# A change to a kernel

A Trainium2 kernel in Tile. Each change is traced through the code before it is run; then its result is given, and at the end why.

## The inputs

From the reference program:

~~~python
D_MODEL = 1024
BATCH = 1
SEQ = 256
DEPTH = 1
DEC_BATCH = 8
DEC_SEQ = 4
PAST_LEN = 1024
PAGE_SIZE = 128
D_PLE = 256
A_GROUPS = 4
A_WIDTH = 128
A_CHUNK = 128
A_DIM = A_GROUPS * A_WIDTH
B_HEADS = 8
B_HEAD_DIM = 64
B_DIM = B_HEADS * B_HEAD_DIM
MOBA_BLOCK = 256
MOBA_TOPK = 3
Q_BLOCK = 64
D_FF = 4 * D_MODEL
IN_DIM = 2 * A_DIM + 3 * B_DIM
EPS = 1e-6
kernel_name = "hymba_gmlp_moba_decode_step"
_drawn_inputs = setup_inputs
def setup_inputs(seed: int = 0) -> dict:
    key = jax.random.key(seed)
    ks = jax.random.split(key, 24)
    n_pages = PAST_LEN // PAGE_SIZE
    n_used = DEC_BATCH * n_pages
    n_pool = n_used + (n_used + 3) // 4
    f32 = jnp.float32
    nrm = lambda k, shp, sc: jax.random.normal(k, shp, f32) * sc
    gain = lambda k, shp: 1.0 + 0.05 * jax.random.normal(k, shp, f32)
    page_table = jax.random.permutation(ks[6], n_pool)[:n_used].reshape(DEC_BATCH, n_pages).astype(jnp.int32)
    return {
        "x_prompt": nrm(ks[0], (BATCH, SEQ, D_MODEL), 1.0),
        "x_sample": nrm(ks[1], (DEC_BATCH, DEC_SEQ, D_MODEL), 1.0),
        "p_prompt": nrm(ks[2], (DEPTH, BATCH, SEQ, D_PLE), 1.0),
        "p_sample": nrm(ks[3], (DEPTH, DEC_BATCH, DEC_SEQ, D_PLE), 1.0),
        "cache_k": nrm(ks[4], (DEPTH, n_pool, PAGE_SIZE, B_HEADS, B_HEAD_DIM), 1.0),
        "cache_v": nrm(ks[5], (DEPTH, n_pool, PAGE_SIZE, B_HEADS, B_HEAD_DIM), 1.0),
        "page_table": page_table,
        "ln1": gain(ks[7], (DEPTH, D_MODEL)),
        "w_in": nrm(ks[8], (DEPTH, D_MODEL, IN_DIM), D_MODEL ** -0.5),
        "a_v_norm": gain(ks[9], (DEPTH, A_GROUPS, A_WIDTH)),
        "a_ws": nrm(ks[10], (DEPTH, A_GROUPS, A_CHUNK, A_CHUNK), A_CHUNK ** -0.5),
        "a_bs": gain(ks[11], (DEPTH, A_GROUPS, A_CHUNK)),
        "q_norm": gain(ks[12], (DEPTH, B_HEAD_DIM)),
        "k_norm": gain(ks[13], (DEPTH, B_HEAD_DIM)),
        "w_out": nrm(ks[14], (DEPTH, A_DIM + B_DIM, D_MODEL), (A_DIM + B_DIM) ** -0.5),
        "ln2": gain(ks[15], (DEPTH, D_MODEL)),
        "w_up": nrm(ks[16], (DEPTH, D_MODEL, D_FF), D_MODEL ** -0.5),
        "w_down": nrm(ks[17], (DEPTH, D_FF, D_MODEL), D_FF ** -0.5),
        "ln3": gain(ks[18], (DEPTH, D_MODEL)),
        "w_ple_gate": nrm(ks[19], (DEPTH, D_MODEL, D_MODEL), D_MODEL ** -0.5),
        "w_ple_proj": nrm(ks[20], (DEPTH, D_PLE, D_MODEL), D_PLE ** -0.5),
        "ple_norm": gain(ks[21], (DEPTH, D_MODEL)),
    }
def setup_inputs(seed=0):
    import zlib
    import numpy as np
    out = dict(_drawn_inputs(seed))
    spreads = {}
    factors = {'a_bs': 2.705, 'q_norm': 8.0, 'ln3': 8.0, 'ple_norm': 3.587}
    for name, (base, spread) in spreads.items():
        noise = np.random.default_rng([zlib.crc32(name.encode()), seed]).standard_normal(out[name].shape)
        drawn = base * np.exp(spread * noise) if base else spread * noise
        out[name] = __import__('jax').numpy.asarray(drawn.astype(out[name].dtype))
    for name, factor in factors.items():
        out[name] = (out[name] * factor).astype(out[name].dtype)
    return out
~~~

## The kernel

This version passes the check below. Lines that stand in the diff are not repeated here, as marked.

~~~python
from contextlib import ExitStack
import concourse.bass as bass
import concourse.tile as tile
from concourse import mybir
from concourse._compat import with_exitstack
F32 = mybir.dt.float32
F32R = mybir.dt.float32r
I32 = mybir.dt.int32
AF = mybir.ActivationFunctionType
OP = mybir.AluOpType
AX = mybir.AxisListType
N = 288
NP = 256
NS = 32
D = 1024
EPS = 1e-6
SCALE = 0.125
NEG = -1e30
NRAW = 4
NHI = 3
# ... lines 21 to 38 stand in the diff
                     y_o, k_o, vp_o, vs_o, s_o):
    nc = tc.nc
    pe, act, dve, pool, sp = nc.tensor, nc.scalar, nc.vector, nc.gpsimd, nc.sync
    sb = ctx.enter_context(tc.tile_pool(name="sb", bufs=1))
    ps = ctx.enter_context(tc.tile_pool(name="ps", bufs=1, space=bass.MemoryType.PSUM))
    uid = [0]
    def stile(shape, tag, bufs=1, dt=F32):
        uid[0] += 1
        return sb.tile(shape, dt, name=f"{tag}_{uid[0]}", tag=tag, bufs=bufs)
    def ptile(tag, bufs):
        uid[0] += 1
        return ps.tile([128, 512], F32, name=f"{tag}_{uid[0]}", tag=tag, bufs=bufs)
    def mm_ps():
        return ptile("mm", 3)
    def misc_ps():
        return ptile("misc", 3)
    def s_ps():
        return ptile("S", 2)
    def tmp():
# ... lines 58 to 70 stand in the diff
    first = stile([128, 1], "first")
    act.activation(first, eps, AF.Abs_reciprocal_sqrt)
    heps = stile([128, 1], "heps")
    dve.memset(heps, -0.5 * EPS)
    ln1 = lambda k: vec_sb[:, k:k + 1]
    ln2 = lambda k: vec_sb[:, 8 + k:9 + k]
    ln3 = lambda k: vec_sb[:, 16 + k:17 + k]
    plen = lambda k: vec_sb[:, 24 + k:25 + k]
    avn = lambda k: vec_sb[:, 32 + k:33 + k]
# ... lines 80 to 161 stand in the diff
        due(1)
        if unit is not None:
# ... lines 164 to 184 stand in the diff
    def split(dh, dl, src, scale=None):
        if scale is None:
            act.activation(dh, src, AF.Copy)
            dve.tensor_tensor(dl, src, dh.bitcast(F32), OP.subtract)
        else:
            act.activation(dh, src, AF.Copy, scale=scale)
# ... lines 191 to 197 stand in the diff
        act.activation(y, ss, AF.Abs_reciprocal_sqrt, bias=eps, scale=1.0 / count)
        act.activation(v, ss, AF.Identity, bias=heps, scale=-0.5 / count)
        act.activation(y2, y, AF.Square)
        return y, v, y2
    def rsqrt_dve(r, y, v, y2):
        dve.tensor_tensor(v, v, y2, OP.mult)
        dve.scalar_tensor_tensor(r, v, 1.5, y, OP.add, OP.mult)
    def g_rstd(name, acc):
        t = rsqrt_act(stat(acc, ones), D)
        yield 0
        st[name] = stile([128, N], "rs", 2)
        rsqrt_dve(st[name], *t)
    st = {}
    def k8(c, A, B, p=None):
        p = mm_ps() if p is None else p
        for k in range(8):
# ... lines 214 to 219 stand in the diff
    load_w(0, 2)
    load_x(act, 1, 2)
    load_x(act, 2, 4)
    load_x(act, 4, 6)
    load_w(1, 2)
    load_w(2, 2)
# ... lines 226 to 231 stand in the diff
    xacc = tmp()
    warm = misc_ps()
    for _ in range(NWARM):
        pe.matmul(warm[:, 0:128], lhsT=ones, rhs=ones, start=True, stop=True)
    qp = [s_ps(), s_ps(), mm_ps(), mm_ps()]
    for c in range(4):
        for i in range(2):
            k = 2 * c + i
            split(Ah[:, k], Al[:, k], h[:, k], ln1(k))
            split_hi(c, 512 * i, 512 * i + 512)
            split_lo(c, 512 * i, 512 * i + 512)
            for j in range(4):
                s = slice(512 * i + 128 * j, 512 * i + 128 * j + 128)
# ... lines 245 to 258 stand in the diff
        st["p"] = [t[:, 2 * N * i:2 * N * i + 2 * N].rearrange("p (k n) -> p k n", k=2) for i in range(2)]
        split(*st["p"], p_sb)
    def u_ple(c, i):
        ph, pl = st["p"]
        ps = []
        for j in range(4):
            p = mm_ps() if j % 2 else misc_ps()
            ps.append(p)
            for k in range(2):
                s = slice(512 * k + 128 * j, 512 * k + 128 * j + 128)
                mm3(p[:, :N], hi[c][:, s], lo[c][:, s], ph[:, k], pl[:, k], k == 0, k == 1)
# ... lines 270 to 286 stand in the diff
        rsqrt_dve(r, *t)
        for m in range(8):
            yield 1
# ... lines 290 to 311 stand in the diff
                src = dst[pp, NP:N].rearrange("p (b q) -> p b q", b=8)
                if hh:
                    act.activation(Qb[pp, j, :, :, 2 * j + hh], src, AF.Copy)
                else:
                    dve.tensor_copy(Qb[pp, j, :, :, 2 * j + hh], src)
# ... lines 317 to 324 stand in the diff
    vn_s = stile([NS, 512], "vns")
    def u_v(c):
        p = k8(c, Ah, Al)
# ... lines 328 to 349 stand in the diff
                r = tmp()
                rsqrt_dve(r, *ts[j % 2])
                dst = st["a"][:, j]
# ... lines 353 to 375 stand in the diff
        pe.matmul(p[:, NP:N], lhsT=an[0:NS, 256:384], rhs=abd_sb[:, g, :], start=True, stop=True)
        yield 1
        Mh, Ml = mix()
        t = tmp()
        dve.tensor_tensor(t[:, :NP].rearrange("p (c t) -> p c t", c=2), p[:, :NP].rearrange("p (c t) -> p c t", c=2),
                          abs_sb[:, g:g + 1, :].to_broadcast([128, 2, 128]), OP.add)
        dve.tensor_tensor(t[:, NP:].rearrange("p (b t) -> p b t", b=8), p[:, NP:N].rearrange("p (b t) -> p b t", b=8),
                          abs_sb[:, g:g + 1, 0:4].to_broadcast([128, 8, 4]), OP.add)
        dve.tensor_tensor(t, t, st["u"][:, g], OP.mult)
# ... lines 385 to 448 stand in the diff
            st[f"S{n // 2}"] = s_ps()
        S = st[f"S{n // 2}"]
        c0 = 256 * (n % 2)
        for j in range(4):
            for b in range(4):
                q0 = 256 * j + 128 * g + 32 * b
# ... lines 455 to 466 stand in the diff
            st["bm"] = stile([128, 5], "bm", 2)
            st["ow"] = stile([128, NS], "ow", 2)
        bs, bm, ow = st["bs"], st["bm"], st["ow"]
        dve.tensor_reduce(bs[:, n:n + 1], S[:, c0:c0 + 256], AX.X, OP.add)
        dve.tensor_reduce(bm[:, n:n + 1], S[:, c0:c0 + 256], AX.X, OP.max)
        if n < 3:
            return
        S0, S1 = st["S0"], st["S1"]
        dve.tensor_tensor(ow, po[:, 0:NS], omask[:, 32 * g:32 * g + 32], OP.add)
        dve.tensor_reduce(bm[:, 4:5], ow, AX.X, OP.max)
        P = stile([128, 4 * N], "T4" if g else "T5")
        s1 = stile([128, 8], "s1", 2)
        w4 = stile([128, 4], "w4", 2)
        b5 = stile([128, 5], "b5", 2)
        dve.tensor_reduce(s1[:, 0:1], bs, AX.X, OP.min)
        dve.scalar_tensor_tensor(w4, bs, s1[:, 0:1], iota, OP.is_le, OP.mult)
        dve.tensor_reduce(s1[:, 1:2], w4, AX.X, OP.max)
        dve.tensor_scalar(b5[:, 0:4], w4, s1[:, 1:2], NEG, op0=OP.is_equal, op1=OP.mult)
        dve.memset(b5[:, 4:5], 0.0)
        dve.tensor_tensor(bm, bm, b5, OP.add)
        dve.tensor_reduce(s1[:, 2:3], bm, AX.X, OP.max)
        dve.tensor_scalar(b5, b5, s1[:, 2:3], SCALE, op0=OP.subtract, op1=OP.mult)
        sm = stile([128, 5], "sm", 2)
        for n in range(4):
            act.activation(P[:, 256 * n:256 * n + 256], (S0, S1)[n // 2][:, 256 * (n % 2):256 * (n % 2) + 256],
                           AF.Exp, bias=b5[:, n:n + 1], scale=SCALE, accum_out=sm[:, n:n + 1])
        act.activation(P[:, 1024:1056], ow, AF.Exp, bias=b5[:, 4:5], scale=SCALE, accum_out=sm[:, 4:5])
        yield 0
        rs = stile([128, 1], "rsum", 2)
# ... lines 496 to 517 stand in the diff
            for b in range(4):
                pe.matmul(st["O"][32 * b:32 * b + 32, :], lhsT=PT[0:NS, 1024 + 32 * b:1056 + 32 * b], rhs=vn_s,
                          start=True, stop=False, tile_position=(0, 32 * b))
        O = st["O"]
        for j in range(2):
            for b in range(4):
                c = 128 * (2 * n + j) + 32 * b
# ... lines 525 to 546 stand in the diff
            p = mm_ps()
            P.append(p)
            for k in range(4):
                s = slice(256 * k + 128 * jj, 256 * k + 128 * jj + 128)
                mm3(p[:, :N], hi[c][:, s], lo[c][:, s], Mh[:, 4 * half + k], Ml[:, 4 * half + k], k == 0, k == 3)
        yield 1
        for jj in range(2):
            m = 2 * i + jj
            dve.tensor_tensor(h[:, m], h[:, m], P[jj][:, :N], OP.add)
            if half:
                if jj == 0:
                    st[f"L{i}"] = stile([128, 4 * N], f"T{i + 1}")
                t = st[f"L{i}"].bitcast(F32R).rearrange("p (k s n) -> p k s n", k=2, s=2)
                residual(m, t[:, jj, 0], t[:, jj, 1], ln2(m))
    def residual(m, dh, dl, g):
        split(dh, dl, h[:, m], g)
        if m == 0:
            st["acc"] = stile([128, N], "acc", 1)
            act.activation(st["acc"], h[:, m], AF.Square)
        else:
# ... lines 567 to 582 stand in the diff
            return in_units[c // 4](c)
        if PLE <= c < PLE + 2:
# ... lines 585 to 606 stand in the diff
            load_p()
        elif op == "s":
            tc.keep_in_program_order(sp.dma_start(s_o, st["a"][:, :, NP:N]))
        elif op == "S":
            for o, t in ((k_o, st["k"]), (vp_o, vn_p), (vs_o, vn_s)):
                tc.keep_in_program_order(sp.dma_start(o, t))
    hid = []
    for s in range(4):
        t = stile([128, 4096], "kv", NKV)
        hid += [t[:, 2 * N * i:2 * N * i + 2 * N] for i in range(7)]
    for nm in ("T5", "T6"):
        t = stile([128, 4 * N], nm)
        hid += [t[:, 2 * N * i:2 * N * i + 2 * N] for i in range(2)]
    hid = [t.bitcast(F32R).rearrange("p (s n) -> p s n", s=2) for t in hid]
    class Parts:
        def __init__(self, s):
            self.s = s
        def __getitem__(self, ix):
            k = ix[1]
            return st[f"L{k // 2}"].bitcast(F32R).rearrange("p (k s n) -> p k s n", k=2, s=2)[:, k % 2, self.s]
    def u_up(c, m):
        if m == 1:
            yield from ()
        p = k8(c, Parts(0), Parts(1))
        yield 2 if m == 0 else 1
        t, r = tmp(), tmp()
        dve.tensor_tensor(t, p, st["r2"], OP.mult)
        dve.scalar_tensor_tensor(r, t, 0.0, t, OP.max, OP.mult)
# ... lines 635 to 642 stand in the diff
            st["dp"] = mm_ps()
        p = st["dp"]
        for k in range(8):
            s = slice(128 * k, 128 * k + 128)
            x = hid[8 * kg + k]
            mm3(p[:, :N], hi[c][:, s], lo[c][:, s], x[:, 0], x[:, 1], kg == 0 and k == 0, kg == 3 and k == 7)
        if kg < 3:
            return
        yield 1
        dve.tensor_tensor(h[:, m], h[:, m], p[:, :N], OP.add)
        residual(m, Gh[:, m], Gl[:, m], ln3(m))
    def u_gate(c, m):
        p = k8(c, Gh, Gl)
        yield 2 if m == 0 else 1
        t = tmp()
        for n in (slice(0, N),) if m < 7 else (slice(0, N // 2), slice(N // 2, N)):
# ... lines 659 to 670 stand in the diff
        wn += 1
    Gh = stile([128, 8, N], "Ah", dt=F32R)
    Gl = stile([128, 8, N], "Al", dt=F32R)
    for m in range(8):
        for kg in range(4):
            step(u_dn(wn, m, kg), wn)
# ... lines 677 to 702 stand in the diff
           ln2, w_up, w_down, ln3, w_ple_gate, w_ple_proj, ple_norm):
    import numpy as np
    import concourse.bacc as _bacc
    from concourse.bass_utils import run_bass_kernel_spmd as _run
    A = lambda a: np.asarray(a)
    x = np.concatenate([A(x_prompt).reshape(NP, D), A(x_sample).reshape(NS, D)])
    p = np.concatenate([A(p_prompt).reshape(NP, 256), A(p_sample).reshape(NS, 256)])
    feat = lambda a: a.T.reshape(-1, 128, N).transpose(1, 0, 2)
    def chunks(m, kt, nf):
        a = A(m)
# ... lines 713 to 719 stand in the diff
        [head[:PLE], chunks(A(w_ple_proj)[0], 2, 512), head[PLE:], chunks(A(w_up)[0], 8, 128),
         chunks(A(w_down)[0], 8, 128), chunks(A(w_ple_gate)[0], 8, 128)])
    kc = A(cache_k)[0].reshape(NPOOL, 128, 4, 2, 64).transpose(0, 3, 4, 2, 1).reshape(NPOOL, 128, 512)
    vc = A(cache_v)[0].reshape(NPOOL, 128, 512)
    c8 = lambda a: A(a).reshape(-1, 128).T
    vec = np.concatenate([c8(ln1), c8(ln2), c8(ln3), c8(ple_norm), A(a_v_norm)[0].T,
                          np.tile(A(q_norm)[0], 2)[:, None], np.tile(A(k_norm)[0], 2)[:, None]], axis=1)
    ws = A(a_ws)[0]
    aws = ws.transpose(2, 0, 1)
    abd = np.zeros((8, 4, 4, 8, 4), np.float32)
    for b in range(8):
        abd[b, :, :, b, :] = ws[:, :4, :4].transpose(2, 0, 1)
    ins = {
        "w": wall, "xT": feat(x), "pT": feat(p), "kT": kc, "vP": vc,
        "pt": A(page_table).reshape(1, 64), "vec": vec, "const": _constants(),
        "aws": aws, "abd": abd.reshape(NS, 4, NS), "abs": A(a_bs)[0],
    }
    ins = {k: np.ascontiguousarray(v) for k, v in ins.items()}
    outs = {"y_o": (128, 8, N), "k_o": (128, 4, N), "vp_o": (128, 2, 512), "vs_o": (NS, 512), "s_o": (128, 4, NS)}
    nc = _bacc.Bacc("TRN2", target_bir_lowering=False, num_devices=1)
    args = [nc.dram_tensor(k, v.shape, mybir.dt.from_np(v.dtype), kind="ExternalInput").ap() for k, v in ins.items()]
    args += [nc.dram_tensor(k, s, F32, kind="ExternalOutput").ap() for k, s in outs.items()]
    with tile.TileContext(nc) as tc:
        tile_decode_step(tc, *args)
    r = _run(nc, [ins], core_ids=[0]).results[0]
    tok = lambda a: np.ascontiguousarray(np.asarray(a).transpose(2, 1, 0).reshape(a.shape[2], -1))
    y, k, s = (tok(r[n]) for n in ("y_o", "k_o", "s_o"))
    vp = np.ascontiguousarray(np.asarray(r["vp_o"]).transpose(1, 0, 2))
    return (y[:NP].reshape(1, NP, D), y[NP:].reshape(8, 4, D),
            k[:NP].reshape(1, 1, NP, 8, 64), vp.reshape(1, 1, NP, 8, 64),
            k[NP:].reshape(1, 8, 4, 8, 64), np.asarray(r["vs_o"]).reshape(1, 8, 4, 8, 64),
            s.reshape(1, 8, 4, 4, 128))
~~~

## The check

Each version is built for the chip and then run in the instruction-level simulator with its race detector on. The run must end, and the outputs must be finite and agree with the reference within bounds. A version can fail by a data race, a semaphore race, a deadlock, NaN or inf, wrong values, a read of memory that it has not written, or a refusal by the build. The simulator fills memory that was never written with NaN and refuses most reads of bytes that still belong to an earlier tile. Tile gives a tile its slot at its first write; tiles of one tag take their slots in the order in which the code first writes them, while other ready work may be reordered; a deadlock over slots is found when the kernel is built.

## Change 1, to the kernel above

~~~diff
--- before.py
+++ after.py
@@ -21,18 +21,10 @@
 NKV = 4
 NTMP = 7
 PLE = 24
-NWARM = 9
-W_HOLD = 24
-PAGE_HOLD = 126
-LEAD = 2
+NWARM = 10
 NPOOL = 80
-QUEUES_START = "ssssssss"
-N_START = 2
-QUEUES = "ssspspsp"
-QUEUES_END = "sapppspa"
 ORDER = (
-    "w w w m T T T w w w w w w w w T w w - w w w T - T G G s T G A G T w T T T A A - A - T w - "
-    "T T w w T T P w S w w w w w"
+    "w r w m w w T w w T w w T w w T w w w T w w T w T T A S G G T A s G G T T T P A w w T A w T w T w T w w w w w"
 ).split()
 @with_exitstack
 def tile_decode_step(ctx: ExitStack, tc: tile.TileContext, w, xT, pT, kT, vP, pt, vec, const, aws, abd, abs_,
@@ -58,13 +50,14 @@
         return stile([128, N], "tmp", NTMP)
     pt_sb = stile([1, 64], "pt", dt=I32)
     vec_sb = stile([128, 38], "vec")
-    cst = stile([128, 604], "const")
+    cst = stile([128, 732], "const")
     aws_sb = stile([128, 4, 128], "aws")
     abd_sb = stile([NS, 4, NS], "abd")
     abs_sb = stile([128, 4, 128], "abs")
     ones = stile([128, 128], "ones")
     eps = stile([128, 1], "eps")
     pool.dma_start(pt_sb, pt)
+    dve.tensor_scalar(pt_sb, pt_sb, NPOOL - 1, 0, op0=OP.min, op1=OP.max)
     sp.dma_start(vec_sb, vec)
     dve.memset(ones, 1.0)
     dve.memset(eps, EPS)
@@ -80,82 +73,85 @@
     qng = vec_sb[:, 36:37]
     kng = vec_sb[:, 37:38]
     ident = cst[:, 0:128]
-    cmask = cst[:, 128:256]
-    blk = cst[:, 256:384]
-    omask = cst[:, 384:448]
-    hmask = cst[:, 448:456]
-    sel = cst[:, 456:472]
-    iota = cst[:, 472:476]
-    tri = cst[:, 476:604]
+    cmask = cst[:, 128:384]
+    blk = cst[:, 384:512]
+    omask = cst[:, 512:576]
+    hmask = cst[:, 576:584]
+    sel = cst[:, 584:600]
+    iota = cst[:, 600:604]
+    tri = cst[:, 604:732]
     h = stile([128, 8, N], "h")
-    e = stile([128, 8, N], "e")
+    early = stile([128, 8 * N], "e")
     Qbd = stile([128, 4 * N], "T6")
     pool.memset(Qbd, 0.0)
     Qb = Qbd[:, :1024].rearrange("p (j b q h) -> p j b q h", j=4, b=8, q=4, h=8)
     NW = w.shape[0]
     raw, hi, lo = {}, {}, {}
     def load_w(c, parts=1):
-        if c >= NW or c in raw:
-            return
         raw[c] = stile([128, 1024], "raw", NRAW)
         n = 1024 // parts
         for i in range(parts):
             sp.dma_start(raw[c][:, n * i:n * i + n], w[c][:, n * i:n * i + n])
     def split_hi(c, a=0, b=1024):
-        if c >= NW:
-            return
         if a == 0:
             hi[c] = stile([128, 1024], "hi", NHI, F32R)
         act.activation(hi[c][:, a:b], raw[c][:, a:b], AF.Copy)
     def split_lo(c, a=0, b=1024):
-        if c >= NW:
-            return
         if a == 0:
             lo[c] = stile([128, 1024], "lo", NHI, F32R)
         dve.tensor_tensor(lo[c][:, a:b], raw[c][:, a:b], hi[c][:, a:b].bitcast(F32), OP.subtract)
-    kvt = {}
-    pace = {"pe": 0.0, "dma": 0.0, "page": 0, "used": 0, "w": 8, "split": 4, "wn": 0}
-    def load_pages(us, tile_needed=-1):
-        pace["pe"] += us
-        while pace["page"] < 128:
-            t, i = divmod(pace["page"], 8)
-            if t >= pace["used"] + NKV or (t > tile_needed and pace["dma"] >= pace["pe"] + LEAD):
+    kvt, pages = {}, {}
+    def load_page(t, i):
+        if i == 0:
+            kvt[t] = stile([128, 4096], "kv", NKV)
+        g, kind, n = t // 8, (t // 4) % 2, t % 4
+        idx = (4 * g + i // 2) * 8 + 2 * n + i % 2
+        if idx // 4 not in pages:
+            pages[idx // 4] = nc.values_load_multi_w_load_instructions(
+                pt_sb[0:1, idx // 4 * 4:idx // 4 * 4 + 4], (sp.engine,), min_val=0, max_val=NPOOL - 1,
+                skip_runtime_bounds_check_because="the table is clamped to the pool on the chip")[1]
+        src = (vP if kind else kT)[bass.ds(pages[idx // 4][idx % 4], 1)].rearrange("o p f -> p (o f)")
+        sp.dma_start(kvt[t][:, 512 * i:512 * (i + 1)], src)
+    loads = []
+    cur = {"load": 0, "used": 0, "split": 4, "wn": 0, "pe": 0.0}
+    def pump():
+        while cur["load"] < len(loads):
+            kind, n, i = loads[cur["load"]]
+            if n >= (cur["split"] + NRAW if kind == "w" else cur["used"] + NKV):
                 return
-            if i == 0:
-                kvt[t] = stile([128, 4096], "kv", NKV)
-            g, kind, n = t // 8, (t // 4) % 2, t % 4
-            b4, j = i // 2, i % 2
-            eng = {"s": sp, "p": pool, "a": act}[(QUEUES_START if t < N_START else QUEUES if t < 13 else QUEUES_END)[i]]
-            idx = (4 * g + b4) * 8 + 2 * n + j
-            page = eng.value_load(pt_sb[0:1, idx:idx + 1], min_val=0, max_val=NPOOL - 1)
-            src = (vP if kind else kT)[bass.ds(page, 1)].rearrange("o p f -> p (o f)")
-            eng.dma_start(kvt[t][:, 512 * i:512 * (i + 1)], src)
-            pace["page"] += 1
-            pace["dma"] += 0.73
+            if kind == "w":
+                load_w(n)
+            else:
+                load_page(n, i)
+            cur["load"] += 1
     pending = []
     def resume(gen):
         r = next(gen, None)
-        if r is not None:
-            pending.append([int(r), 2 if r == 0 else int(2 * r) % 2, gen])
+        if r is None:
+            return
+        if isinstance(r, tuple):
+            pending.append([0, 1, cur["pe"] + r[0], gen])
+        else:
+            pending.append([r, 0 if r else 2, 0.0, gen])
     def due(phase):
         while True:
-            q = next((q for q in pending if q[0] == 0 and q[1] == phase), None)
+            q = next((q for q in pending if q[0] == 0 and q[1] == phase and q[2] <= cur["pe"]), None)
             if q is None:
                 return
             pending.remove(q)
-            resume(q[2])
-    def step(unit=None, weights=None, us=2.95):
+            resume(q[3])
+            if phase == 1:
+                due(2)
+    def step(unit=None, weights=None):
         if weights is not None:
-            pace["wn"] = weights
-            for c in range(pace["split"], weights + 1):
-                load_w(c)
-                split_hi(c)
-                split_lo(c)
-                pace["split"] = c + 1
-        ahead = [c for c in range(pace["split"], pace["wn"] + 3) if c in raw]
+            cur["wn"] = weights
+            while cur["split"] <= weights:
+                split_hi(cur["split"])
+                split_lo(cur["split"])
+                cur["split"] += 1
+        ahead = [c for c in range(cur["split"], cur["wn"] + 3) if c in raw]
         for c in ahead:
             split_hi(c)
-            pace["split"] = c + 1
         for q in pending:
             q[0] = max(q[0] - 1, 0)
         due(0)
@@ -164,21 +160,34 @@
             resume(unit)
         for c in ahead:
             split_lo(c)
-        for c in range(pace["w"], pace["split"] + NRAW):
-            if c in raw or c >= NW:
-                pace["w"] = c + 1
-            elif c < W_HOLD or pace["page"] >= PAGE_HOLD:
-                load_w(c)
-                pace["w"] = c + 1
-                pace["dma"] += 1.46
-            else:
-                break
-        load_pages(us)
+            cur["split"] = c + 1
+        pump()
         due(2)
+    def lacks(*names):
+        return any(done.get(k, 0) < n for k, n in names)
+    def need(*names):
+        while lacks(*names):
+            assert pending, names
+            for q in list(pending):
+                if q in pending:
+                    pending.remove(q)
+                    resume(q[3])
     def drain():
         while pending:
+            for q in pending:
+                q[2] = 0.0
             step()
+    done = {}
+    def finish(name):
+        done[name] = done.get(name, 0) + 1
+    def mm(out, lhsT, rhs, us, **kw):
+        pe.matmul(out, lhsT=lhsT, rhs=rhs, **kw)
+        cur["pe"] += us
+    def tr(out, src, us=0.11):
+        pe.transpose(out, src, ident)
+        cur["pe"] += us
     def mm3(out, wh, wl, xh, xl, start, stop):
+        cur["pe"] += 0.4
         pe.matmul(out, lhsT=wh, rhs=xh, start=start, stop=False)
         pe.matmul(out, lhsT=wh, rhs=xl, start=False, stop=False)
         pe.matmul(out, lhsT=wl, rhs=xh, start=False, stop=stop)
@@ -191,7 +200,7 @@
             dve.scalar_tensor_tensor(dl, src, scale, dh.bitcast(F32), OP.mult, OP.subtract)
     def stat(src, lhsT):
         p = misc_ps()
-        pe.matmul(p[:, :N], lhsT=lhsT, rhs=src, start=True, stop=True)
+        mm(p[:, :N], lhsT, src, 0.49, start=True, stop=True)
         return p[:, :N]
     def rsqrt_act(ss, count):
         y, v, y2 = tmp(), tmp(), tmp()
@@ -214,6 +223,16 @@
             s = slice(128 * k, 128 * k + 128)
             mm3(p[:, :N], hi[c][:, s], lo[c][:, s], A[:, k], B[:, k], k == 0, k == 7)
         return p[:, :N]
+    def plan():
+        wn, kn = 4, 0
+        for op in ORDER:
+            if op == "w":
+                loads.append(("w", wn, 0))
+                wn += 1
+            elif op == "T":
+                loads.extend(("t", kn, i) for i in range(8))
+                kn += 1
+        loads.extend(("w", c, 0) for c in range(wn, NW))
     def load_x(eng, a, b):
         eng.dma_start(h[:, a:b], xT[:, a:b])
     load_x(act, 0, 1)
@@ -226,6 +245,7 @@
     load_w(3, 2)
     load_x(sp, 6, 8)
     sp.dma_start(cst, const)
+    plan()
     Ah = stile([128, 8, N], "Ah", dt=F32R)
     Al = stile([128, 8, N], "Al", dt=F32R)
     sqx = [stile([128, 4, N], "T2"), stile([128, 4, N], "T3")]
@@ -245,14 +265,12 @@
                 mm3(qp[j][:, :N], hi[c][:, s], lo[c][:, s], Ah[:, k], Al[:, k], k == 0, k == 7)
         if c % 2:
             act.activation(sqx[c // 2], h[:, 2 * c - 2:2 * c + 2], AF.Square)
-        load_w(4 + c)
+    pump()
     dve.tensor_tensor(sqx[0], sqx[0], sqx[1], OP.add)
     dve.tensor_tensor(sqx[0][:, 0:2], sqx[0][:, 0:2], sqx[0][:, 2:4], OP.add)
     dve.tensor_tensor(xacc, sqx[0][:, 0], sqx[0][:, 1], OP.add)
-    for _ in g_rstd("r1", xacc):
-        pass
     def load_p():
-        t = stile([128, 4 * N], "T5")
+        t = stile([128, 4 * N], "T1")
         p_sb = t[:, :2 * N].rearrange("p (k n) -> p k n", k=2)
         act.dma_start(p_sb, pT)
         t = stile([128, 4 * N], "T6").bitcast(F32R)
@@ -270,17 +288,21 @@
             if j % 2:
                 if j == 3:
                     yield 1
+                if "e" not in st:
+                    st["e"] = stile([128, 8, N], "e")
+                e = st["e"]
                 for jj in (j - 1, j):
                     act.activation(e[:, 4 * i + jj], ps[jj][:, :N], AF.Copy)
     def g_embed():
         acc = stile([128, N], "acc", 1)
+        e = st["e"]
         act.activation(acc, e[:, 0], AF.Square)
         for m in range(1, 8):
             yield 1
             q = tmp()
             act.activation(q, e[:, m], AF.Square)
             dve.tensor_tensor(acc, acc, q, OP.add)
-        yield 1.5
+        yield (3.0,)
         t = rsqrt_act(stat(acc, ones), D)
         yield 0
         r = stile([128, N], "rs", 2)
@@ -290,22 +312,24 @@
             dve.scalar_tensor_tensor(e[:, m], e[:, m], plen(m), r, OP.mult, OP.mult)
     def in_tile(c, name, tag):
         j = c % 4
+        finish("in")
         if j == 0:
             st[name] = stile([128, 4, N], tag)
         return j, st[name][:, j]
     def u_qk(c, name, tag, g):
-        p = qp[c][:, :N] if c < 4 else k8(c, Ah, Al)
-        yield 1
+        p = qp[c][:, :N] if c < 4 else k8(c, Ah, Al, misc_ps() if c == 5 else None)
+        yield 2 if c == 4 else 1
         j, dst = in_tile(c, name, tag)
         dve.tensor_tensor(dst, p, st["r1"], OP.mult)
         sq = tmp()
         act.activation(sq, dst, AF.Square)
-        yield 2.5 if c in (2, 3) else 1.5
+        yield (2.2,)
         t = rsqrt_act(stat(sq, blk), 64)
         yield 0
         r = tmp()
         rsqrt_dve(r, *t)
         dve.scalar_tensor_tensor(dst, dst, g, r, OP.mult, OP.mult)
+        finish(name)
         if name == "q":
             for hh in range(2):
                 pp = slice(64 * hh, 64 * hh + 64)
@@ -317,8 +341,8 @@
     def nat(src, dst_p, dst_s):
         p = misc_ps()
         for c in range(2):
-            pe.transpose(p[:, 128 * c:128 * c + 128], src[:, 128 * c:128 * c + 128], ident)
-        pe.transpose(p[0:NS, 256:384], src[:, NP:N], ident)
+            tr(p[:, 128 * c:128 * c + 128], src[:, 128 * c:128 * c + 128])
+        tr(p[0:NS, 256:384], src[:, NP:N])
         act.activation(dst_p, p[:, 0:256].rearrange("p (c f) -> p c f", c=2), AF.Copy)
         act.activation(dst_s, p[0:NS, 256:384], AF.Copy)
     vn_p = stile([128, 2, 512], "vnp")
@@ -328,22 +352,23 @@
         yield 1
         j, dst = in_tile(c, "v", "T4")
         dve.tensor_tensor(dst, p, st["r1"], OP.mult)
-        yield 1.5
+        yield (2.0,)
         f = slice(128 * j, 128 * j + 128)
         nat(dst, vn_p[:, :, f], vn_s[:, f])
+        finish("v")
     def u_a(c):
         p = k8(c, Ah, Al)
         yield 1
         j, dst = in_tile(c, "a", "T5")
         dve.tensor_tensor(dst, p, st["r1"], OP.mult)
         act.activation(dst, dst, AF.Gelu_apprx_tanh)
-        sq = stile([128, 384], "PP" if j < 2 else "PPT", 2)[:, :N]
+        sq = early[:, 384 * j:384 * j + N]
         act.activation(sq, dst, AF.Square)
         st[f"sq{j}"] = sq
         if j < 3:
             return
         for i in range(2):
-            yield 1.5
+            yield (2.5,)
             ts = [rsqrt_act(stat(st[f"sq{j}"], ones), 128) for j in (2 * i, 2 * i + 1)]
             yield 0
             for j in (2 * i, 2 * i + 1):
@@ -353,23 +378,27 @@
                 dve.scalar_tensor_tensor(dst, dst, avn(j), r, OP.mult, OP.mult)
         for j in range(4):
             if j % 2 == 0:
-                yield 1.5
-            t = stile([128, 384], "PP" if j < 2 else "PPT", 2)
+                yield (3.0,)
+            t = early[:, 384 * j:384 * j + 384]
             st[f"an{j}"] = t
             nat(st["a"][:, j], t[:, :256].rearrange("p (c f) -> p c f", c=2), t[0:NS, 256:384])
+            finish("a")
     def u_u(c):
         p = k8(c, Ah, Al)
         yield 1
         j, dst = in_tile(c, "u", "T1")
         dve.tensor_tensor(dst, p, st["r1"], OP.mult)
         act.activation(dst, dst, AF.Gelu_apprx_tanh)
+        finish("u")
     def mix():
         if "m" not in st:
             st["m"] = (stile([128, 8, N], "Ah", dt=F32R), stile([128, 8, N], "Al", dt=F32R))
         return st["m"]
     def u_g(g):
+        need(("u", 4), ("a", 4))
         an = st[f"an{g}"]
         p = misc_ps()
+        cur["pe"] += 1.0
         for c in range(2):
             pe.matmul(p[:, 128 * c:128 * c + 128], lhsT=an[:, 128 * c:128 * c + 128], rhs=aws_sb[:, g, :],
                       start=True, stop=True)
@@ -385,64 +414,62 @@
         act.activation(Mh[:, g], t, AF.Copy)
         yield 0
         dve.tensor_tensor(Ml[:, g], t, Mh[:, g].bitcast(F32), OP.subtract)
+        finish("g")
     def u_A(j):
         qn, kn = st["q"], st["k"]
+        need(("q", 4), ("k", 4))
         S = [misc_ps(), misc_ps()]
         for q0, c0, n in ((0, 0, 128), (128, 256, 256)):
             for hh in range(2):
                 pp = slice(64 * hh, 64 * hh + 64)
-                pe.matmul(S[hh][:, c0:c0 + n], lhsT=qn[pp, j, q0:q0 + 128], rhs=kn[pp, j, 0:n], start=True, stop=False,
-                          tile_position=(64 * hh, 0))
-            for hh in range(2):
-                pe.matmul(S[hh][:, c0 + n - 128:c0 + n], lhsT=mask_r[:, 0:128], rhs=mask_r[:, 128:256],
-                          start=False, stop=True)
+                mm(S[hh][:, c0:c0 + n], qn[pp, j, q0:q0 + 128], kn[pp, j, 0:n], 0.21, start=True, stop=True,
+                   tile_position=(64 * hh, 0))
         yield 1
         mx = stile([128, 4], "pmx", 2)
         sm = stile([128, 4], "psm", 2)
         if j % 2:
-            t = stile([128, 4 * N], "T5")
-            P = [t[:, 0:384], t[:, 384:768]]
+            P = [early[:, 1536:1920], early[:, 1920:2304]]
         else:
             P = [stile([128, 384], "PP", 2) for _ in range(2)]
         for hh in range(2):
-            dve.tensor_reduce(mx[:, 2 * hh:2 * hh + 1], S[hh][:, 0:128], AX.X, OP.max)
-            dve.tensor_reduce(mx[:, 2 * hh + 1:2 * hh + 2], S[hh][:, 256:512], AX.X, OP.max)
+            for i, (a, b) in enumerate(((0, 128), (256, 512))):
+                dve.tensor_tensor_reduce(P[hh][:, 128 * i:128 * i + b - a], S[hh][:, a:b], cmask[:, 256 - b + a:], 1.0,
+                                         -3e38, OP.add, OP.max, mx[:, 2 * hh + i:2 * hh + i + 1])
         dve.tensor_scalar(mx, mx, -SCALE, None, op0=OP.mult)
         for hh in range(2):
-            act.activation(P[hh][:, 0:128], S[hh][:, 0:128], AF.Exp, bias=mx[:, 2 * hh:2 * hh + 1], scale=SCALE,
-                           accum_out=sm[:, 2 * hh:2 * hh + 1])
-            act.activation(P[hh][:, 128:384], S[hh][:, 256:512], AF.Exp, bias=mx[:, 2 * hh + 1:2 * hh + 2],
-                           scale=SCALE, accum_out=sm[:, 2 * hh + 1:2 * hh + 2])
+            for i, (a, b) in enumerate(((0, 128), (128, 384))):
+                act.activation(P[hh][:, a:b], P[hh][:, a:b], AF.Exp, bias=mx[:, 2 * hh + i:2 * hh + i + 1], scale=SCALE,
+                               accum_out=sm[:, 2 * hh + i:2 * hh + i + 1])
         yield 0
         dve.reciprocal(sm, sm)
         for hh in range(2):
-            dve.tensor_scalar(P[hh][:, 0:128], P[hh][:, 0:128], sm[:, 2 * hh:2 * hh + 1], None, op0=OP.mult)
-            dve.tensor_scalar(P[hh][:, 128:384], P[hh][:, 128:384], sm[:, 2 * hh + 1:2 * hh + 2], None, op0=OP.mult)
-        yield 1.5
-        if j % 2:
-            t = stile([128, 4 * N], "T1")
-            PT = [t[:, 0:384], t[:, 384:768]]
-        else:
-            PT = [stile([128, 384], "PPT", 2) for _ in range(2)]
+            for i, (a, b) in enumerate(((0, 128), (128, 384))):
+                dve.tensor_scalar(P[hh][:, a:b], P[hh][:, a:b], sm[:, 2 * hh + i:2 * hh + i + 1], None, op0=OP.mult)
+        yield (6.0,)
+        PT = [stile([128, 384], "PPT", 4) for _ in range(2)]
         for hh in range(2):
             p = misc_ps()
             for c in range(3):
-                pe.transpose(p[:, 128 * c:128 * c + 128], P[hh][:, 128 * c:128 * c + 128], ident)
+                tr(p[:, 128 * c:128 * c + 128], P[hh][:, 128 * c:128 * c + 128])
             if hh:
                 dve.tensor_copy(PT[hh], p[:, 0:384])
             else:
                 act.activation(PT[hh], p[:, 0:384], AF.Copy)
-        yield 1.5
+        yield (2.0,)
+        while lacks(("v", 4), ("in", 20)):
+            yield (1.0,)
         Mh, Ml = mix()
         p = misc_ps()
         for kt, n in ((0, 256), (1, 128)):
             for hh in range(2):
                 f = slice(128 * j + 64 * hh, 128 * j + 64 * hh + 64)
-                pe.matmul(p[64 * hh:64 * hh + 64, 256 - n:256], lhsT=vn_p[:, kt, f], rhs=PT[hh][:, 256 * kt:256 * kt + n],
-                          start=kt == 0, stop=kt == 1, tile_position=(0, 64 * hh))
+                mm(p[64 * hh:64 * hh + 64, 256 - n:256], vn_p[:, kt, f], PT[hh][:, 256 * kt:256 * kt + n], 0.21,
+                   start=kt == 0, stop=kt == 1, tile_position=(0, 64 * hh))
         yield 1
         split(Mh[:, 4 + j, :NP], Ml[:, 4 + j, :NP], p[:, 0:256])
+        finish("A")
     def u_K(t):
+        need(("q", 4))
         g, n = t // 8, t % 4
         kt = kvt[t].rearrange("p (b j c s) -> p b j c s", b=4, j=2, c=4)
         if n % 2 == 0:
@@ -455,12 +482,14 @@
                 pe.matmul(S[32 * b:32 * b + 32, c0:c0 + 256].rearrange("p (j s) -> p j s", j=2),
                           lhsT=Qbd[:, q0:q0 + 32], rhs=kt[:, b, :, j, :],
                           start=j == 0, stop=j == 3, tile_position=(0, 32 * b))
+        cur["pe"] += 1.9
         if n == 3:
+            need(("k", 4))
             po = misc_ps()
             for j in range(4):
                 pe.matmul(po[:, 0:NS], lhsT=Qbd[:, 256 * j + 128 * g:256 * j + 128 * g + 128],
                           rhs=st["k"][:, j, NP:N], start=j == 0, stop=j == 3)
-        pace["used"] += 1
+        cur["used"] += 1
         yield 1
         if n == 0:
             st["bs"] = stile([128, 4], "bs", 2)
@@ -496,22 +525,25 @@
         dve.tensor_reduce(rs, sm, AX.X, OP.add)
         dve.reciprocal(rs, rs)
         st[f"rs{g}"] = rs
-        yield 2.5
+        yield (5.5,)
         PT = stile([128, 4 * N], "PT")
         for i in range(2):
             p = misc_ps()
             for c in range(4):
-                pe.transpose(p[:, 128 * c:128 * c + 128], P[:, 512 * i + 128 * c:512 * i + 128 * c + 128], ident)
+                tr(p[:, 128 * c:128 * c + 128], P[:, 512 * i + 128 * c:512 * i + 128 * c + 128])
             if i:
                 dve.tensor_copy(PT[:, 512 * i:512 * i + 512], p)
             else:
                 act.activation(PT[:, 512 * i:512 * i + 512], p, AF.Copy)
         p = misc_ps()
-        pe.transpose(p[0:NS, 0:128], P[:, 1024:1056], ident)
+        tr(p[0:NS, 0:128], P[:, 1024:1056])
         dve.tensor_copy(PT[0:NS, 1024:1152], p[0:NS, 0:128])
         st[f"PT{g}"] = PT
+        finish(f"PT{g}")
     def u_V(t):
         g, n = t // 8, t % 4
+        need((f"PT{g}", 1), ("v", 4))
+        cur["pe"] += 1.9
         PT, vt = st[f"PT{g}"], kvt[t]
         if n == 0:
             st["O"] = s_ps()
@@ -525,22 +557,25 @@
                 v0 = 512 * (2 * b + j)
                 pe.matmul(O[32 * b:32 * b + 32, :], lhsT=PT[:, c:c + 32], rhs=vt[:, v0:v0 + 512],
                           start=False, stop=n == 3 and j == 1, tile_position=(0, 32 * b))
-        pace["used"] += 1
+        cur["used"] += 1
         if n < 3:
             return
         yield 1
         Om = stile([128, 4 * N], "T4")[:, :512]
         dve.scalar_tensor_tensor(Om.rearrange("p (h d) -> p h d", h=8), O.rearrange("p (h d) -> p h d", h=8),
                                  st[f"rs{g}"], hmask[:, :, None].to_broadcast([128, 8, 64]), OP.mult, OP.mult)
-        yield 1.5
+        yield (1.6,)
         Mh, Ml = mix()
         p = misc_ps()
+        cur["pe"] += 0.9
         for j in range(4):
             pe.matmul(p[:, 16 * j:16 * j + 16], lhsT=Om[:, 128 * j:128 * j + 128], rhs=sel, start=True, stop=True)
         yield 1
         tk = slice(NP + 16 * g, NP + 16 * g + 16)
         split(Mh[:, 4:8, tk], Ml[:, 4:8, tk], p[:, 0:64].rearrange("p (j t) -> p j t", j=4))
+        finish("O")
     def u_out(c, half, i):
+        need(("g", 4), *((("A", 4), ("O", 2)) if half else ()))
         Mh, Ml = mix()
         P = []
         for jj in range(2):
@@ -567,16 +602,14 @@
             q = tmp()
             act.activation(q, h[:, m], AF.Square)
             dve.tensor_tensor(st["acc"], st["acc"], q, OP.add)
-    mask_r = stile([128, 256], "maskr", dt=F32R)
     def mask_aws():
-        act.activation(mask_r, cst[:, 0:256], AF.Copy)
         tc.keep_in_program_order(pool.dma_start(aws_sb, aws))
         tc.keep_in_program_order(pool.dma_start(abd_sb, abd))
         tc.keep_in_program_order(pool.dma_start(abs_sb, abs_.partition_broadcast(128)))
         dve.tensor_tensor(aws_sb, aws_sb, tri[:, None, :].to_broadcast([128, 4, 128]), OP.mult)
         dve.tensor_tensor(abd_sb, abd_sb, tri[0:NS, None, 0:NS].to_broadcast([NS, 4, NS]), OP.mult)
     in_units = (
-        lambda c: u_qk(c, "q", "T2", qng), lambda c: u_qk(c, "k", "T3", kng), u_v, u_u, u_a,
+        lambda c: u_qk(c, "q", "T2", qng), lambda c: u_qk(c, "k", "T3", kng), u_v, u_a, u_u,
     )
     def u_w(c):
         if c < 20:
@@ -585,22 +618,24 @@
             return u_ple(c, c - PLE)
         half, i = divmod(c - 20 - 2 * (c > PLE), 4)
         return u_out(c, half, i)
-    for c in range(4):
-        resume(u_w(c))
     wn, kn, cnt = 4, 0, {"G": 0, "A": 0}
     for op in ORDER:
         if op == "w":
             step(u_w(wn), wn)
             wn += 1
         elif op == "T":
-            load_pages(0, kn)
-            step((u_V if (kn // 4) % 2 else u_K)(kn), us=2.1)
+            step((u_V if (kn // 4) % 2 else u_K)(kn))
             kn += 1
         elif op in "GA":
-            step((u_g if op == "G" else u_A)(cnt[op]), us=1.0 if op == "G" else 2.0)
+            step((u_g if op == "G" else u_A)(cnt[op]))
             cnt[op] += 1
         elif op == "-":
-            step(us=0.5)
+            step()
+        elif op == "r":
+            for _ in g_rstd("r1", xacc):
+                pass
+            for c in range(4):
+                resume(u_w(c))
         elif op == "m":
             mask_aws()
         elif op == "P":
@@ -635,8 +670,8 @@
         act.activation(hid[m][:, 0], r, AF.Copy)
         yield 0
         dve.tensor_tensor(hid[m][:, 1], r, hid[m][:, 0].bitcast(F32), OP.subtract)
-    def rstd_at(n, name):
-        yield n + 0.5
+    def rstd_at(us, name):
+        yield (us,)
         yield from g_rstd(name, st["acc"])
     def u_dn(c, m, kg):
         if kg == 0:
@@ -659,12 +694,12 @@
             dve.tensor_tensor(t[:, n], p[:, n], st["r3"][:, n], OP.mult)
             act.activation(t[:, n], t[:, n], AF.Sigmoid)
         for n in (slice(0, N),) if m < 7 else (slice(0, N // 2), slice(N // 2, N)):
-            dve.tensor_tensor(t[:, n], t[:, n], e[:, m, n], OP.mult)
+            dve.tensor_tensor(t[:, n], t[:, n], st["e"][:, m, n], OP.mult)
             dve.tensor_tensor(h[:, m, n], t[:, n], h[:, m, n], OP.add)
             sp.dma_start(y_o[:, m, n], h[:, m, n])
     for m in range(32):
         if m == 1:
-            resume(rstd_at(1, "r2"))
+            resume(rstd_at(0.0, "r2"))
         if m == 4:
             resume(g_embed())
         step(u_up(wn, m), wn)
@@ -677,26 +712,33 @@
             wn += 1
     for m in range(8):
         if m == 1:
-            resume(rstd_at(1, "r3"))
+            resume(rstd_at(0.0, "r3"))
         step(u_gate(wn, m), wn)
         wn += 1
     drain()
+    in_order(tc, mybir.EngineType.PE)
+    in_order(tc, mybir.EngineType.SP)
+def in_order(tc, engine):
+    found = [i for i in tc.nc.cur_bb.bb.instructions if i.engine == engine]
+    for a, b in zip(found, found[1:]):
+        tc.add_manual_dep(b, a.name, mybir.DependencyInfo(mybir.DependencyClass.NoSync, mybir.DependencyReason.DATA),
+                          reason="in_order")
 def _constants():
     import numpy as np
-    c = np.zeros((128, 604), np.float32)
+    c = np.zeros((128, 732), np.float32)
     i = np.arange(128)
     c[:, 0:128] = np.eye(128)
-    c[:, 128:256] = np.where(i[None, :] <= i[:, None], 0.0, NEG)
-    c[:, 256:384] = (i[:, None] // 64 == i[None, :] // 64)
+    c[:, 256:384] = np.where(i[None, :] <= i[:, None], 0.0, NEG)
+    c[:, 384:512] = (i[:, None] // 64 == i[None, :] // 64)
     b4, q = i // 32, (i % 32) // 8
     for g in range(2):
         key = np.arange(32)
         ok = (key[None, :] // 4 == (4 * g + b4)[:, None]) & (key[None, :] % 4 <= q[:, None])
-        c[:, 384 + 32 * g:416 + 32 * g] = np.where(ok, 0.0, NEG)
-    c[:, 448:456] = (i[:, None] % 8 == np.arange(8)[None, :])
-    c[:, 456:472] = (i[:, None] // 8 == np.arange(16)[None, :])
-    c[:, 472:476] = np.arange(1, 5)[None, :]
-    c[:, 476:604] = (i[None, :] >= i[:, None])
+        c[:, 512 + 32 * g:544 + 32 * g] = np.where(ok, 0.0, NEG)
+    c[:, 576:584] = (i[:, None] % 8 == np.arange(8)[None, :])
+    c[:, 584:600] = (i[:, None] // 8 == np.arange(16)[None, :])
+    c[:, 600:604] = np.arange(1, 5)[None, :]
+    c[:, 604:732] = (i[None, :] >= i[:, None])
     return c
 def kernel(x_prompt, x_sample, p_prompt, p_sample, cache_k, cache_v, page_table,
            ln1, w_in, a_v_norm, a_ws, a_bs, q_norm, k_norm, w_out,
@@ -713,7 +755,7 @@
         a = a.reshape(a.shape[0] // (128 * kt), kt, 128, a.shape[1] // nf, nf)
         return a.transpose(3, 0, 2, 1, 4).reshape(-1, 128, 1024)
     wi = A(w_in)[0]
-    cols = [wi[:, s:s + 512] for s in (1024, 1536, 2048, 0, 512)]
+    cols = [wi[:, s:s + 512] for s in (1024, 1536, 2048, 512, 0)]
     wo = A(w_out)[0]
     head = np.concatenate([chunks(cols[0], 2, 512)] + [chunks(c, 8, 128) for c in cols[1:]] + [chunks(wo[:512], 4, 256), chunks(wo[512:], 4, 256)])
     wall = np.concatenate(
~~~

### Trace

1. The hunks, in order.
   - Constants: `NWARM` 10, pacing and queue constants removed, new `ORDER`.
   - `cst` grows from 604 to 732 columns. `pt_sb` gains a clamp on DVE.
   - Slices of `cst` move. `e` becomes `early`, a flat [128, 2304] tile of tag "e".
   - Loading: `load_page`, `loads`, `pump` and `plan`, with every weight and page DMA on SP. `need`, `lacks`, `finish`, `mm` and `tr` are new.
   - Resumption: tuple yields wait for a PE time in `cur["pe"]`.
   - `load_p` stages in T1. `st["e"]` is a second tile of tag "e".
   - `u_a` puts its squares and transposes in `early`, and `in_units` and `cols` exchange a and u.
   - `u_A`: mask added by `tensor_tensor_reduce`; odd `P` in `early`; "PPT" gets 4 slots.
   - `mask_r` is removed. PE and SP are put in program order by `in_order`.
   - `_constants` is relaid, and `st["e"]` replaces `e` in the gate.

2. Constants. `cmask = cst[:, 128:384]` has columns 128:256 zero and 256:384 causal. For width 128, `256 - b + a` is 128, so the causal half is taken. For width 256 it is 0, so the zero half and then the causal half are taken. The other slices (384:512, 512:576, 576:584, 584:600, 600:604, 604:732) match `_constants` exactly.

3. The a and u exchange in the host. Old columns 0 and 512 held u and a. New `cols` ends in `512, 0`, and `in_units` ends in `u_a, u_u`. Chunks 12 to 15 are a and 16 to 19 are u, so values and names agree.

4. Page loading. Does the clamp precede the register reads? `dve.tensor_scalar(pt_sb, pt_sb, NPOOL - 1, 0, ...)` is written before any load in `pump`, and Tile tracks that dependence. The index is (4g + i//2)*8 + 2n + i%2: for t=0, i=7 it is 25, and `pages[6][1]` is entry 25. For g=1, n=3, i=7 it is 63, the last entry.

5. Bounds of `early`. Squares occupy 384j to 384j+288, at most 1440. The `an` tiles end at 1536. Odd `P` occupies 1536:1920 and 1920:2304, and 8*288 = 2304. The `an` pieces and the two `P` pieces are disjoint and fit.

6. Legality in `u_A`. The new `tensor_tensor_reduce` reads one PSUM tensor, `S[hh]`, and one SBUF tensor, `cmask`. The Trainium skill's PSUM page allows a VectorE instruction at most one tensor input from PSUM, so this is within it. The widths are 128 against 128 and 256 against 256. The exponentials then read the SBUF copy `P[hh]`, with its mask already added.

7. Tag T6. `Qbd` holds it until the last K tile, then `load_p` writes the next T6 tile. Op `P` stands after the last K step. T1 holds `st["u"]` until the last G, whose multiply is resumed one step later, and T steps lie between that and `P`. Both hold.

8. Tag T5. Two tiles meet there early on: `in_tile(c, "a", "T5")` and `P = stile([128, 4 * N], "T4" if g else "T5")` for g=0, each with one slot. Which is first written first?
   - The head of `ORDER` is w4, r, w5, m, w6, w7, T0, w8, w9, T1, w10, w11, T2, w12, w13, T3, w14, w15, w16, T4.
   - `u_a(12)` runs its matmuls in step w12 and does `yield 1`. At step w13 the count falls to 0 and `due(0)` resumes it. `dve.tensor_tensor(dst, p, st["r1"], OP.mult)` is the first write of `st["a"]`.
   - `u_K(3)` runs at T3 and does `yield 1`. Its `P` is first written by the `AF.Exp` activation in step w14.
   - So `st["a"]` takes T5, and the attention `P` of group 0 waits for its release.

9. Did the old order avoid this? There a was chunks 16 to 19, first written around step w17, while T3 stood after w14, putting `P` first. The exchange of a and u moves `st["a"]` four chunks earlier, across `P`. The lifetime order on T5 is therefore reversed by this change.

10. When can `st["a"]` be released? Only after all its accessors, among them:
    - the later tile writes of u_a(13..15);
    - the in-place normalisation;
    - the transposes `nat(st["a"][:, j], ...)`;
    - the store `sp.dma_start(s_o, st["a"][:, :, NP:N])` at op `s`.

    Op `s` stands after the second A, well behind T4.

11. Does the rest of the work reach those accessors without `P`? `u_V(4)` begins with `need((f"PT{g}", 1), ("v", 4))`, which forces the rest of `u_K(3)` to be emitted. Its transposes `tr(p[:, ...], P[...])` and the V matmuls reading `PT` go on PE.
    - `u_a(15)` starts in step w15 and writes in step w16. It must then pass `(2.5,)` twice and a `(3.0,)` before its first `nat`.
    - The P continuation was queued from step w14 with `(5.5,)`. Two k8 units add 6.4 to `cur["pe"]`, so it resumes near w16; at the latest `need` resumes it at T4.
    - Inside that `need`, pending entries are resumed one stage per sweep. The P generator has one stage left before `finish("PT0")`, while u_a(15) has several before `nat`.
    - So the transposes of `P` precede the transposes of `st["a"]` in PE program order.

12. Could the scheduler move the `nat` transposes ahead? `in_order(tc, mybir.EngineType.PE)` adds an edge from every PE instruction to the one before it. That closes a cycle:
    - the exponentials of `P` wait for the T5 slot;
    - the slot waits for the `nat` transposes of `st["a"]`;
    - those wait, on PE, for the transposes of `P`;
    - those wait for the exponentials.

13. A second cycle does not rest on step 11. SP is also in order. The `s_o` store is behind page loads of K tiles 8 and onward. `if n >= (... cur["used"] + NKV)` lets tile 8 be emitted once V tile 4 has been emitted. With `NKV = 4` its slot needs the matmuls of V tile 4, which need `PT0` and so `P`. The store that releases T5 thus also waits for `P`.

14. Tag "e". `early` is last read by the odd `P` transposes of `u_A(3)`, and `st["e"]` is first written by the copies of chunk 24. `A` stands before w22, w23 and w24, and its `(6.0,)` wait is covered by the 3.2 and 1.9 steps between. Chunk 24's first copies come after its first products. This looks closed, though with less margin than before.

15. Forecast. Addresses, masks and operand forms check out. The fault met first is the one-slot tag T5: `st["a"]` is written before group 0's `P`, yet is released only by work that PE and SP order behind `P`. No schedule satisfies this, and the build's slot allocation should find it as a deadlock. The residual doubt is in the hand count of `ORDER`.

Verdict before the run: it deadlocks (chance of passing: 13 in 100).

### Result

The version deadlocked.

~~~text
DeadlockException: Deadlock detected!
Tile T5_164_1005 (needed by I-1018, InstActivation from kernel.py::520) is waiting for a slot of tag 'T5' of pool 'sb' (bufs=1); all of that tag's slots are held by T5_156_924.
Tile T1_268_1704 (needed by I-1705, InstDMACopy from kernel.py::275) is waiting for a slot of tag 'T1' of pool 'sb' (bufs=1); all of that tag's slots are held by T1_178_1117.
Tile kv_194_1173 (needed by I-1183, InstDMACopy from kernel.py::114) is waiting for a slot of tag 'kv' of pool 'sb' (bufs=4); all of that tag's slots are held by kv_142_809, kv_154_913, kv_160_957, kv_162_990.
If the tiles on a line above must be live at the same time, raise bufs= for their tag or give some of them another tag.
  line 784, in kernel: with tile.TileContext(nc) as tc:
~~~

## Trying a fix

Steps 8 to 13 found this. T5_156_924 is `st["a"]`; T5_164_1005 is group 0's `P`, needed by I-1018. The T1 and kv lines follow from it. The tags must swap with the units: `a` in free T1, `u`, first written after `P`, in T5.

~~~diff
--- before.py
+++ after.py
@@ -360,5 +360,5 @@
         p = k8(c, Ah, Al)
         yield 1
-        j, dst = in_tile(c, "a", "T5")
+        j, dst = in_tile(c, "a", "T1")
         dve.tensor_tensor(dst, p, st["r1"], OP.mult)
         act.activation(dst, dst, AF.Gelu_apprx_tanh)
@@ -387,5 +387,5 @@
         p = k8(c, Ah, Al)
         yield 1
-        j, dst = in_tile(c, "u", "T1")
+        j, dst = in_tile(c, "u", "T5")
         dve.tensor_tensor(dst, p, st["r1"], OP.mult)
         act.activation(dst, dst, AF.Gelu_apprx_tanh)
~~~

`P` now takes T5 in step w14, and its transposes are emitted by T4, before `u` is first written in step w17. T1 passes from `a` to `load_p` after op `s`, whose store needs nothing from `load_p`. Both tags keep their size, so no space is added. The remaining risk is a fault hidden so far, chiefly tag "e" between `u_A(3)` and chunk 24, or a slot of "tmp" or PSUM. Chance of passing: 84 in 100.

The patched version passed the check.

The pass confirms that giving `a` T1 and `u` T5 ends the deadlock; the patched version was not run on a chip. It cures the fault for the check and keeps the exchange of units. `load_p` now waits for `a`'s store. The forecast's "first written in step w17" is false: `u_u(16)` resumes in step T4, in `due(0)`, ahead of `P`'s transposes. That is harmless, since its DVE write can wait for them.

## Why change 1 failed

The rule is in the checker's stated slot order: a one-slot tag goes to the tile whose first write stands first in the code, and the next tile waits for every accessor of that one. Such an order fails when one of those accessors is itself queued behind the waiting tile, here through `in_order`. In the earlier kernel a was chunks 16 to 19, so `P` was T5's first tile, in step w15.

On a chip. The build stops while the instructions are being ordered, so no program exists and nothing reaches a chip.

The trace in hindsight. Steps 8 to 10 decided it, and the recount agrees: T5 is first written by `st["a"]` in w13 and by `P` in w14, and the store stands after the second A. Step 12's PE cycle and step 13's SP cycle are both in the code. The message names neither in-order edge, and no run tested either alone. The doubt of step 15 is settled for the order on T5. Step 14's reading of tag "e" agrees with the pass of the patched version, which leaves that tag as it was.

To carry over. When a change moves the first write of a tile in a one-slot tag ahead of another user of that tag, list every accessor that must run before release. Check that none waits for work that needs the later tile, whether through data, through a slot of another tag, or through its place on an engine forced into program order.
